# A change to a kernel

A Trainium2 kernel in raw Bass. Each change is traced through the code before it is run; then its result is given, and at the end why.

## The inputs

From the reference program:

~~~python
D_MODEL = 1024
BATCH = 1
SEQ = 1024
DEPTH = 1
DEC_BATCH = 8
DEC_SEQ = 4
PAST_LEN = 512
PAGE_SIZE = 128
NSA_HEADS = 8
NSA_KV_HEADS = 2
NSA_GROUP = NSA_HEADS // NSA_KV_HEADS
NSA_HEAD_DIM = 64
NSA_WIDTH = NSA_HEADS * NSA_HEAD_DIM
NSA_KV_WIDTH = NSA_KV_HEADS * NSA_HEAD_DIM
CMP_BLOCK = 32
CMP_STRIDE = 16
CMP_HIDDEN = 2 * NSA_HEAD_DIM
SEL_BLOCK = 64
SEL_TOPN = 16
WINDOW = 512
GLA_HEADS = 4
GLA_KEY_WIDTH = D_MODEL // 2
GLA_VAL_WIDTH = D_MODEL
GLA_DK = GLA_KEY_WIDTH // GLA_HEADS
GLA_DV = GLA_VAL_WIDTH // GLA_HEADS
GLA_GATE_RANK = 16
GLA_GATE_TAU = 16.0
GLA_CHUNK = 32
Q_BLOCK = 128
NORM_EPS = 1e-6
NEG_INF = -1e30
TINY = 1e-30
FORCE_BONUS = 1e4
IN_SIZES = (NSA_WIDTH, 6 * NSA_KV_WIDTH, 3 * NSA_HEADS, NSA_WIDTH, GLA_KEY_WIDTH, GLA_KEY_WIDTH, GLA_VAL_WIDTH, GLA_GATE_RANK, GLA_VAL_WIDTH, 2 * D_MODEL)
D_IN = NSA_WIDTH * 2 + 6 * NSA_KV_WIDTH + 3 * NSA_HEADS + 2 * GLA_KEY_WIDTH + 2 * GLA_VAL_WIDTH + GLA_GATE_RANK + 2 * D_MODEL
~~~

The reference program's inputs, by name, type and shape:

~~~text
x_prompt: float32 [1, 1024, 1024]
x_sample: float32 [8, 4, 1024]
cache_k_cmp: float32 [1, 40, 128, 2, 64]
cache_v_cmp: float32 [1, 40, 128, 2, 64]
cache_k_slc: float32 [1, 40, 128, 2, 64]
cache_v_slc: float32 [1, 40, 128, 2, 64]
cache_k_win: float32 [1, 8, 512, 2, 64]
cache_v_win: float32 [1, 8, 512, 2, 64]
state_gla: float32 [1, 8, 4, 128, 256]
page_table: int32 [8, 4]
norm_g: float32 [1, 1024]
w_in: float32 [1, 1024, 6952]
phi_k_pe: float32 [1, 32, 64]
phi_k_w1: float32 [1, 2048, 128]
phi_k_w2: float32 [1, 128, 64]
phi_v_pe: float32 [1, 32, 64]
phi_v_w1: float32 [1, 2048, 128]
phi_v_w2: float32 [1, 128, 64]
gla_alpha_up: float32 [1, 16, 512]
gla_alpha_b: float32 [1, 512]
gla_norm_g: float32 [1, 256]
w_branch_a: float32 [1, 512, 1024]
w_branch_b: float32 [1, 1024, 1024]
w_out: float32 [1, 1024, 1024]
final_norm_g: float32 [1024]
~~~

## The kernel

This version passes the check below. Parts that the changes do not touch are left out, as marked.

~~~python
from contextlib import ExitStack
import concourse.bass as bass
from concourse import mybir
F32 = mybir.dt.float32
FR = mybir.dt.float32r
I32 = mybir.dt.int32
ALU = mybir.AluOpType
ACT = mybir.ActivationFunctionType
AX = mybir.AxisListType.X
P = 128
D = 1024
KT = D // P
SEQ = 1024
PT = SEQ // P
DB, DS = 8, 4
ST = DB * DS
TILES = PT + 1
TOK = SEQ + ST
NF = TOK // 3
PAST, PAGE, NPAGES, NPOOL = 512, 128, 4, 40
H, G, R, HD = 8, 2, 4, 64
# ... lines 22 to 25 left out
GH, DK, DV = 4, 128, 256
# ... lines 27 to 36 left out
def hybrid_step(nc, a, outs):
# ... lines 38 to 47 left out
    def sem(name):
        if name not in sem_names:
            sem_names[name] = spare.pop() if spare else ctx.enter_context(
                nc.semaphore(name if stage == 0 else f"{name}_{stage}"))
        return sem_names[name]
# ... lines 53 to 63 left out
        def link(ins):
            link_count[name] = link_count.get(name, 0) + 1
            ins.then_inc(s, 1)
            eng.wait_ge(s, link_count[name])
        return link
    with ctx:
        ps = ctx.enter_context(nc.psum_tensor("ps", [P, 8, 512], F32))
        ident = at("ident", [P, P], 0)
# ... lines 72 to 76 left out
        HH = 7232
        hH = at("hH", [P, KT, TOK], HH, FR)
        hL = at("hL", [P, KT, TOK], HH + 33792, FR)
        RING = HH + 67584
# ... lines 81 to 87 left out
        NP = 44
# ... lines 89 to 127 left out
        FIRST = len(tiles)
# ... lines 129 to 139 left out
        class Ring:
            def __init__(self, tiles, raw, wH, wL, nraw, whole):
                self.tiles, self.raw, self.wH, self.wL, self.nraw, self.whole = tiles, raw, wH, wL, nraw, whole
            def load(self, eng, c):
                if c >= self.nraw:
                    eng.wait_ge(sem("w_low"), c - self.nraw + 1)
                self.start(eng, c)
# ... lines 147 to 154 left out
            def high(self, act, c):
                self.loaded(act, c)
                if c >= 2:
                    self.tile_done(act, c - 2)
                    act.wait_ge(sem("w_low"), c - 1)
                n = self.tiles[c].kt * self.tiles[c].m
                nc.scalar.activation(self.wH[:, c % 2, 0:n], self.raw[:, c % self.nraw, 0:n], ACT.Copy)\
                    .then_inc(sem("w_high"), 1)
# ... lines 163 to 174 left out
            def products(self, c, n, bank, xH, xL, k0=0, k1=KT):
                t = self.tiles[c]
                for k in range(k0, min(k1, t.kt)):
                    for i, (w, x) in enumerate(((self.wH, xH), (self.wH, xL), (self.wL, xH))):
                        mm = nc.tensor.matmul(ps[0:t.m, bank, 0:NF], w[:, c % 2, t.m * k:t.m * k + t.m],
                                              x[:, k, NF * n:NF * n + NF], start=(k == 0 and i == 0),
                                              stop=(k == t.kt - 1 and i == 2))
                return mm
        ring = Ring(tiles, raw, wH, wL, 3, FIRST)
# ... lines 184 to 190 left out
        NSTG = 5
# ... lines 192 to 213 left out
        NU = 3 * NP
# ... lines 215 to 224 left out
        def slot_stored(eng, u):
            if u >= NSTG:
                eng.wait_ge(sem(f"p_stored{u % NSTG}"), 16 * (u // NSTG))
# ... lines 228 to 231 left out
        def pe_units(pe, count=1):
            for u in units("pe", count):
# ... lines 234 to 238 left out
                ring.products(c, n, bank, hH, hL).then_inc(sem("u_done"), 1)
        def act_units(act, count=1):
            for u in units("act", count):
# ... lines 242 to 245 left out
                nc.scalar.activation(stg[:, u % NSTG, :], ps[:, bank, 0:NF], func,
                                     scale=DK ** -0.5 if t.kind == "gq" else 1.0).then_inc(sem("f_act"), 1)
                if n == 2 and c + 2 < NT:
                    ring.high(act, c + 2)
        def dve_units(dve, count=1):
            for u in units("dve", count):
                c, n, t, bank = unit_of(u)
                if t.kind in ("za", "zb"):
                    dve.wait_ge(sem("f_act"), u + 1)
                    z, x = stg[:, u % NSTG, :], ps[:, bank, 0:NF]
# ... lines 256 to 261 left out
                if n == 2 and c + 2 < NT:
                    ring.low(dve, c + 2)
        def sp_units(sp, count=1):
            for u in units("sp", count):
                c, n, t, bank = unit_of(u)
                if n == 0 and c + 3 < NT:
                    ring.load(sp, c + 3)
                unit_out(sp, u)
                sp.dma_start(p_spill[c - FIRST][:, NF * n:NF * n + NF], stg[:, u % NSTG, :])\
# ... lines 271 to 277 stand in the diff
            @block.tensor
            def _(pe):
                def turn_x(t):
# ... lines 281 to 287 stand in the diff
                                                 x_all[0:n, t, P * k:P * k + P], ident[0:n, 0:n])
                    mm.then_inc(sem("xT_done"), 1)
                def tile(c):
# ... lines 291 to 294 left out
                    for n in range(3):
                        mm = ring.products(c, n, 3 * (c % 2) + n, hH, hL)
                        if n < 2:
                            for t in keys_turned(c)[n:n + 1]:
# ... lines 299 to 322 stand in the diff
                    n = rows_of(t)
                    if t == 0:
# ... lines 325 to 328 left out
                    for j in range(6):
                        mm = nc.tensor.transpose(ps[0:n, 6 + j // 4, P * (j % 4):P * (j % 4) + P],
                                                 fm_tile(j)[:, P * t:P * t + n], ident[:, :])
                    mm.then_inc(sem("tok_done"), 1)
                def turn_gates():
                    for t in range(TILES):
                        n = rows_of(t)
                        mm = nc.tensor.transpose(ps[0:n, 7, 24 * t:24 * t + 24], gaT[0:24, P * t:P * t + n],
                                                 ident[0:24, 0:24])
# ... lines 338 to 347 left out
            def _(pool):
# ... lines 349 to 357 left out
                pool.dma_start(pt_all, a["page_table"].rearrange("b g -> (b g)").unsqueeze(0)
                               .to_broadcast([P, DB * NPAGES])).then_inc(sem("table"), 16)
                pool.memset(ssq, 1.0).then_inc(sem("consts"), 1)
                for m in (ident, tri):
                    pool.memset(m[:, :], 0.0 if m is ident else 1.0).then_inc(sem("consts0"), 1)
# ... lines 363 to 384 left out
            def _(dve):
                link = linker(dve, "dve_link")
                def variance(i):
                    t0, t1 = norm_groups[i]
                    dve.wait_ge(sem("squares"), t1)
                    link(nc.vector.tensor_scalar(rstd[:, t0:t1], ssq[:, t0:t1], 1.0 / D, EPS, ALU.mult, ALU.add))
                    dve.sem_inc(sem("var_ready"), 1)
                def normed(i):
                    t0, t1 = norm_groups[i]
                    dve.wait_ge(sem("sd_ready"), i + 1)
                    link(nc.vector.reciprocal(rstd[:, t0:t1], ssq[:, t0:t1]))
                    if i == 0:
                        dve.wait_ge(sem("ng_loaded"), 16)
                    for t in range(t0, t1):
                        n = rows_of(t)
                        nc.vector.scalar_tensor_tensor(out=x_all[0:n, t, :], in0=x_all[0:n, t, :],
                                                       scalar=rstd[0:n, t:t + 1], in1=ngb[0:n, :],
                                                       op0=ALU.mult, op1=ALU.mult).then_inc(sem("xn_ready"), 1)
                def low_of_h(t):
# ... lines 404 to 407 left out
                    nc.vector.tensor_tensor(hL[:, :, c], ps[:, b:b + 2, :].rearrange("p b (k c) -> p (b k) c", c=P)
                                            [:, :, 0:n], hH[:, :, c].bitcast(F32), ALU.subtract)\
                        .then_inc(sem("h_low"), 1)
                variance(0)
                normed(0)
                variance(1)
                normed(1)
                low_of_h(0)
                ring.low(dve, 0)
                low_of_h(1)
# ... lines 418 to 432 stand in the diff
                dve.wait_ge(sem("pbase"), 4)
                for q in range(NPAGES):
# ... lines 435 to 438 left out
                    link(nc.vector.tensor_tensor(idx[rr, :], idx[rr, :], pbase[rr, :].to_broadcast([32, DB]), ALU.add))
                dve.sem_inc(sem("idx_ready"), 1)
                for c in range(FIRST):
# ... lines 442 to 445 left out
                    ring.low(dve, c + 2)
# ... lines 447 to 449 left out
            def _(act):
                def squares(i):
                    for t in range(*norm_groups[i]):
                        n = rows_of(t)
                        act.wait_ge(sem(f"x_loaded{t}"), 16)
                        if t >= 1:
                            act.wait_ge(sem("squares"), t)
                        nc.scalar.activation(junk1[0:n, 0:D], x_all[0:n, t, :], ACT.Square,
                                             accum_out=ssq[0:n, t:t + 1]).then_inc(sem("squares"), 1)
                def root(i):
                    t0, t1 = norm_groups[i]
                    act.wait_ge(sem("var_ready"), i + 1)
                    act.wait_ge(sem("squares"), t1)
                    nc.scalar.activation(ssq[:, t0:t1], rstd[:, t0:t1], ACT.Sqrt).then_inc(sem("sd_ready"), 1)
                def high_of_h(t):
# ... lines 465 to 467 left out
                    nc.scalar.activation(hH[:, :, P * t:P * t + n],
# ... lines 469 to 471 left out
                squares(0)
                root(0)
                squares(1)
                root(1)
                high_of_h(0)
                ring.high(act, 0)
                high_of_h(1)
# ... lines 479 to 493 stand in the diff
                for c in range(FIRST):
                    for t in keys_turned(c):
# ... lines 496 to 498 left out
                    ring.high(act, c + 2)
# ... lines 500 to 510 left out
                nc.scalar.activation(gate[0:ST, PT, :], ps[0:ST, 7, 24 * PT:24 * PT + 24], ACT.Sigmoid)\
# ... lines 512 to 514 left out
            def _(sp):
# ... lines 516 to 523 left out
                ring.load(sp, 0)
                load_x(3)
                load_x(4)
                ring.load(sp, 1)
# ... lines 528 to 563 left out
        cleared = retire("w1_loaded")
# ... lines 565 to 573 left out
        with nc.Block() as block:
            @block.tensor
            def _(pe):
# ... lines 577 to 588 left out
                def hidden(st):
                    kv, half = divmod(st, 2)
# ... lines 591 to 654 left out
            def _(pool):
                pool.memset(kc[:, :, :, :], 0.0).then_inc(sem("kc_zero"), 1)
                for s in cleared:
                    pool.sem_clear(s)
# ... lines 659 to 689 left out
            def _(dve):
                link = linker(dve, "dve_link")
                prompt, batches = regroup(nc.vector.tensor_copy, 0, "dve")
                def silu(st):
                    kv, half = divmod(st, 2)
# ... lines 695 to 755 left out
            def _(act):
                copy = lambda dst, src: nc.scalar.activation(dst, src, ACT.Copy)
                prompt, batches = regroup(copy, 1, "act")
                def activations(st):
                    kv, half = divmod(st, 2)
# ... lines 761 to 786 left out
            def _(sp):
                for kv in range(2):
                    sp.dma_start(w2[:, kv, :], a[("phi_k_w2", "phi_v_w2")[kv]][0]).then_inc(sem("w2_loaded"), 16)
                sp.wait_ge(sem("gate_spilled"), 16 * DB)
# ... lines 791 to 797 left out
        cleared = retire()
# ... lines 799 to 815 left out
        ZU = [(0, 2), (1, 2)] + [(gp, br) for gp in range(2) for br in range(2)]
        PU = [(gp, br) for gp, br in ZU if br < 2]
        def fetch_pages(eng, n, which, dst):
# ... lines 819 to 821 left out
            elif n >= 2:
                eng.wait_ge(sem("z_av"), ZU.index(PU[n - 2]) + 1)
# ... lines 824 to 849 left out
        with nc.Block() as block:
            @block.tensor
            def _(pe):
# ... lines 853 to 909 left out
                def values(n, m, c, w):
# ... lines 911 to 920 left out
                    for k in range(w):
                        first = c + k == 0
                        last = m == last_cut(n) and k == w - 1
# ... lines 924 to 955 left out
            def _(pool):
                link = linker(pool, "pool_link")
                for s in cleared:
                    pool.sem_clear(s)
# ... lines 960 to 994 left out
            def _(dve):
# ... lines 996 to 1039 left out
                def score(n, m, c, w):
# ... lines 1041 to 1107 left out
            def _(act):
                copy = lambda dst, src: nc.scalar.activation(dst, src, ACT.Copy)
# ... lines 1110 to 1114 left out
                def cmp_copy(i):
# ... lines 1116 to 1118 left out
                    copy(pPT[:, i % 2, 0, :], ps[:, 4 + i % 2, :]).then_inc(sem("cmp_pT"), 1)
# ... lines 1120 to 1146 left out
                def copies(n, m, c, w):
# ... lines 1148 to 1150 left out
                    copy(pPT[:, m % NPT, 0, 0:P * w], ps[:, 4, 0:P * w]).then_inc(sem("pT_act"), 1)
                    if c == 0 and closes(n - 1):
                        spread((n - 1) // 4)
                def spread(j):
# ... lines 1155 to 1157 left out
                    copy(tmp[:, j % 2, :], ps[:, 4, :]).then_inc(sem("w_copied"), 1)
# ... lines 1159 to 1177 left out
        cleared = retire()
        kp = [at("kp0", [P, 4, 512], RING), at("kp1", [P, 4, 512], HH)]
        vp = at("vp", [P, 2, 4, 512], HH + 8192)
# ... lines 1181 to 1192 left out
        def copy_keys(act, u):
            u2 = PU.index(ZU[u])
            for b in range(NB):
                act.wait_ge(sem("kpT_done"), NB * u2 + b + 1)
                if b == 0 and u2 >= 2:
                    act.wait_ge(sem("z_qk"), u - 1)
                nc.scalar.activation(kpT[:, u2 % 2, b, :], ps[:, 4 + b % 2, :], ACT.Copy).then_inc(sem("kpT_copied"), 1)
# ... lines 1200 to 1223 left out
        S = at("S", [P, 3, DV], 150592)
# ... lines 1225 to 1227 left out
        zero = at("zero", [P, 512], 192736, FR)
        gjunk = at("gjunk", [P, DV], 194784)
        Km = at("Km", [P, 2, P], 195808)
        gss, grs = small[:, 64:100], small[:, 100:136]
# ... lines 1232 to 1235 left out
        oN = at("oN", [ST, 512], 186048)
# ... lines 1237 to 1261 left out
        mring = Ring(merges, m_raw, m_wH, m_wL, 2, 2 * KT)
# ... lines 1263 to 1280 left out
        def load_item(eng, i):
            before = [j for j in range(i) if slots[j] == slots[i]]
            if before:
                consumed(eng, before[-1])
            eng.dma_start(zt[slots[i]][:, :], spill_of(*items[i])).then_inc(sem(f"zt_loaded{slots[i]}"), 16)
# ... lines 1286 to 1336 left out
        def minus_abs(dve, h):
            dve.wait_ge(sem("zl_copied"), h + 1)
            nc.vector.scalar_tensor_tensor(out=ls[:, :], in0=zl[:, :], scalar=-1.0, in1=zl[:, :],
                                           op0=ALU.mult, op1=ALU.min).then_inc(sem("minus_abs"), 1)
        def log_sigmoid(dve, link, h):
            dve.wait_ge(sem("log1p_ready"), h + 1)
            link(nc.vector.scalar_tensor_tensor(out=zl[:, :], in0=zl[:, :], scalar=0.0, in1=ls[:, :],
                                                op0=ALU.min, op1=ALU.subtract))
        def sums(dve, h):
            if h == 0:
                dve.wait_ge(sem("g_reset"), 1)
            if h >= 1:
                dve.wait_ge(sem("from_act"), 3 * h)
            nc.vector.tensor_tensor_scan(bsum[:, :], reset[:, :], zl[:, :], 0.0, ALU.mult, ALU.add)\
                .then_inc(sem("to_act"), 1)
# ... lines 1352 to 1357 left out
        def queries(dve, link, h):
            dve.wait_ge(sem("from_act"), 3 * h + 1)
            dve.wait_ge(sem("qk_loaded"), 32 * (h + 1))
            link(tt(qd[h % 2][:, :], rq[:, 0, :], eb[:, :], ALU.mult))
            link(nc.vector.tensor_copy(ebs[:, h % 2, :], eb[:, SEQ:TOK]))
        def keys(dve, link, h):
            dve.wait_ge(sem("from_act"), 3 * h + 2)
            link(tt(kt[h % 2][:, :], rq[:, 1, :], ls[:, :], ALU.mult))
# ... lines 1366 to 1386 left out
        def tail_sums(h):
            i = h % 2
            scaled(W4[i][:, :, :].rearrange("p t (c i) -> p t c i", c=4), kt[i], h, 0, 12, 4).then_inc(sem("tails_ready"), 1)
        def inputs(h):
            i = h % 2
            scaled(by_chunk(qi[i]), qd[i], h, 0, 0, 4).then_inc(sem("qi_ready"), 1)
        def gates_out(act, h):
# ... lines 1394 to 1404 left out
        def log1p(act, h):
            act.wait_ge(sem("minus_abs"), h + 1)
            nc.scalar.activation(ls[:, :], ls[:, :], ACT.Exp).then_inc(sem("act_link"), 1)
            act.wait_ge(sem("act_link"), h + 1)
            nc.scalar.activation(ls[:, :], ls[:, :], ACT.Ln, bias=1.0).then_inc(sem("log1p_ready"), 1)
# ... lines 1410 to 1431 left out
        def load_qk(sp, h):
            if h >= 1:
                sp.wait_ge(sem("raw_read"), h)
            for j, kind in enumerate(("gq", "gk")):
                sp.dma_start(rq[:, j, :], spill_of(kind, h)).then_inc(sem("qk_loaded"), 16)
        with nc.Block() as block:
            @block.tensor
            def _(pe):
                def turn_pages(u):
# ... lines 1441 to 1452 left out
                def scores(u):
# ... lines 1454 to 1459 left out
                    for b in range(NB):
# ... lines 1461 to 1464 left out
                        else:
                            nc.tensor.matmul(ps[rows, 0, 0:PAST], q, kpT[:, u2 % 2, b, :], start=True, stop=True)
                            mm = nc.tensor.matmul(ps[rows, 1, 0:ST], q, kT[:, br, SEQ:TOK], start=True, stop=True)
                    mm.then_inc(sem("z_qk"), 1)
                def turn_probs(u):
                    gp, br = ZU[u]
# ... lines 1471 to 1474 left out
                    if br == 2:
                        mm = nc.tensor.transpose(ps[0:NCS, 7, 0:P], zP[:, u % 2, 0:NCS], ident[:, :])
                    else:
                        for j in range(4):
                            nc.tensor.transpose(ps[:, 7, P * j:P * j + P], zP[:, u % 2, P * j:P * j + P], ident[:, :])
                        mm = nc.tensor.transpose(ps[0:ST, 6, 2 * P:3 * P], zP[:, u % 2, PAST:NK], ident[:, :])
                    mm.then_inc(sem("zPT_done"), 1)
                def values(u):
                    gp, br = ZU[u]
# ... lines 1484 to 1489 left out
                    else:
                        u2 = PU.index(ZU[u])
                        pe.wait_ge(sem(f"vp_loaded{u2 % 2}"), 16 * NB * (u2 // 2 + 1))
                        for j in range(5):
                            for b in range(NB):
                                rows = slice(32 * b, 32 * b + 32)
                                if j < 4:
                                    mm = nc.tensor.matmul(ps[rows, 6, 0:P], zPT[:, j, rows],
                                                          vp[:, u2 % 2, b, P * j:P * j + P], start=(j == 0), stop=False)
                                else:
                                    mm = nc.tensor.matmul(ps[rows, 6, 0:P], zPT[0:ST, 4, rows],
# ... lines 1501 to 1510 stand in the diff
                        scores(u + 1)
                    values(u)
# ... lines 1513 to 1516 left out
                    elif u == 1:
                        turn_v(pe, 0, 2)
# ... lines 1519 to 1525 stand in the diff
                gates(pe, 2)
            @block.gpsimd
            def _(pool):
# ... lines 1529 to 1531 left out
                link(nc.gpsimd.iota(zx[:, PAST:NK].rearrange("p (b t) -> p b t", t=DS), pattern=[[0, DB], [-1, DS]],
# ... lines 1533 to 1545 left out
                    link(nc.gpsimd.tensor_tensor(zbias[:, gp, 1, :], zbias[:, gp, 0, :], zm[:, :], ALU.add))
                    pool.sem_inc(sem("z_bias"), 1)
# ... lines 1548 to 1560 stand in the diff
                link(nc.gpsimd.affine_select(out=tris[:, :].rearrange("p (b t) -> p b t", t=DS),
                                             in_=tris[:, :].rearrange("p (b t) -> p b t", t=DS), compare_op=ALU.is_ge,
                                             fill=0.0, base=0, pattern=[[-DS, DB], [0, DS]], channel_multiplier=1))
# ... lines 1564 to 1571 stand in the diff
                link(nc.vector.memset(orow[:, :, :], 0.0))
                def score(u):
                    gp, br = ZU[u]
                    nk = NCS if br == 2 else NK
                    dve.wait_ge(sem("z_qk"), u + 1)
                    if u >= 2:
                        dve.wait_ge(sem("z_probs"), u - 1)
                        dve.wait_ge(sem("z_bias"), u - 1)
                    nc.vector.tensor_tensor_reduce(
                        zS[:, u % 2, 0:nk], ps[:, 0:2, :].rearrange("p a c -> p (a c)")[:, 0:nk],
                        zcb if br == 2 else zbias[:, gp, br, :], 1.0, 3e38, ALU.add, ALU.min, zmin[u % 2])\
                        .then_inc(sem("z_scored"), 1)
                def copy_probs(u):
                    br = ZU[u][1]
                    dve.wait_ge(sem("zPT_done"), u + 1)
                    if u >= 1:
                        dve.wait_ge(sem("z_av"), u)
                    if br == 2:
                        nc.vector.tensor_copy(zPT[0:NCS, 0, :], ps[0:NCS, 7, 0:P]).then_inc(sem("zPT_copied"), 1)
                    else:
                        link(nc.vector.tensor_copy(zPT[:, 0:4, :].rearrange("p j c -> p (j c)"), ps[:, 7, :]))
                        nc.vector.tensor_copy(zPT[0:ST, 4, :], ps[0:ST, 6, 2 * P:3 * P]).then_inc(sem("zPT_copied"), 1)
                def output(u):
                    gp, br = ZU[u]
# ... lines 1596 to 1604 left out
                                                        in1=orow[:, gp, :], op0=ALU.mult, op1=ALU.add))
                    nc.vector.scalar_tensor_tensor(out=orow[:, gp, :], in0=ps[:, 6, HD:P], scalar=w1,
# ... lines 1607 to 1647 stand in the diff
                copy = lambda dst, src: nc.scalar.activation(dst, src, ACT.Copy)
                def probs(u):
                    br = ZU[u][1]
# ... lines 1651 to 1653 left out
                        act.wait_ge(sem("zPT_done"), u - 1)
                        act.wait_ge(sem("z_out"), u - 1)
# ... lines 1656 to 1680 stand in the diff
                sp.dma_start(aup[32:48, :], a["gla_alpha_up"][0]).then_inc(sem("aup_loaded"), 16)
                for n in range(NSTG):
                    sp.wait_ge(sem(f"p_stored{n}"), 16 * ((NU - n + NSTG - 1) // NSTG))
                load_v(sp, 0)
                fetch_pages(sp, 1, "k", kp[1][:, :, :])
                load_qk(sp, 0)
                fetch_pages(sp, 1, "v", vp[:, 1, :, :])
                sp.dma_start(o_spill[:, R - 1, :], oTn[:, R - 1, :]).then_inc(sem("o_spilled"), 16)
                fetch_pages(sp, 3, "k", kp[1][:, :, :])
                fetch_pages(sp, 3, "v", vp[:, 1, :, :])
# ... lines 1691 to 1693 left out
                for gp in range(2):
                    sp.wait_ge(sem("z_out"), max(u for u, unit in enumerate(ZU) if unit[0] == gp) + 1)
                    sp.dma_start(orow_spill[NB * gp:NB * gp + NB].rearrange("b x t d -> (b x t) d"), orow[:, gp, :])\
                        .then_inc(sem("orow_spilled"), 16)
        spare.extend(cleared)
        cleared = retire("zl_part", "zl_copied", "minus_abs", "log1p_ready", "to_act", "from_act", "act_link", "raw_read",
                         "elem_done", "tails_ready", "qi_ready", "g_done", "gv_done", "gv_copied", "v_loaded", "qk_loaded")
        with nc.Block() as block:
            @block.tensor
            def _(pe):
# ... lines 1704 to 1718 left out
                def core(h):
                    i = h % 2
# ... lines 1721 to 1728 stand in the diff
                            mm = diagonal_products(h, t)
                        mm.then_inc(sem("at_done"), 1)
                    pe.wait_ge(sem("tails_ready"), h + 1)
                    pe.wait_ge(sem("sS_ready"), DB * h)
                    for t in range(PT):
                        mm = nc.tensor.transpose(ps[:, 2 + t // 4, P * (t % 4):P * (t % 4) + P], W4[i][:, t, :], ident[:, :])
# ... lines 1735 to 1742 left out
                    pe.wait_ge(sem("k4_copied"), 2 * h + 2)
                    for t in range(3):
# ... lines 1745 to 1750 stand in the diff
                        elif h >= 1:
                            pe.wait_ge(sem("go_copied"), ncore * h)
# ... lines 1753 to 1758 left out
                        mm.then_inc(sem("go_done"), 1)
                        if t + 3 < PT:
# ... lines 1761 to 1772 stand in the diff
                    pe.wait_ge(sem("S_ready"), PT * (h + 1))
                    for x in range(4):
                        nc.tensor.matmul(ps[32 * x:32 * x + ST, 3, 0:P], kt[i][:, SEQ:TOK], ident[:, :], start=True, stop=True)
                    nc.tensor.matmul(ps[0:ST, 3, 2 * P:2 * P + ST], ki[i][:, SEQ:TOK], qd[i][:, SEQ:TOK],
# ... lines 1777 to 1780 left out
                    for q in range(2):
# ... lines 1782 to 1786 left out
                        for x in range(4):
                            b = 4 * q + x
                            mm = nc.tensor.matmul(ps[32 * x:32 * x + DS, 6, c], ATs[:, DS * b:DS * b + DS],
                                                  vh[i][0:ST, PT, :], start=False, stop=True)
                    mm.then_inc(sem("go_done"), 1)
                    pe.wait_ge(sem("go_copied"), ncore * h + PT)
                    for q in range(2):
                        for x in range(4):
                            rows = slice(32 * x, 32 * x + ST)
                            mm = nc.tensor.matmul(ps[:, (3, 4, 5, 7)[x], DV * q:DV * q + DV], Km[rows, q, :], vh[i][rows, PT, :],
                                                  start=True, stop=True)
                    mm.then_inc(sem("su_done"), 1)
# ... lines 1799 to 1828 left out
                pe.wait_ge(sem("sS_ready"), DB * GH)
# ... lines 1830 to 1834 left out
                def out_products(t, half, bank, ks):
                    n = rows_of(t)
                    for k in ks:
                        tok = slice(P * t, P * t + n)
                        for i, (m, w) in enumerate(((mixH[:, k, tok], woH), (mixH[:, k, tok], woL), (mixL[k][:, tok], woH))):
                            mm = nc.tensor.matmul(ps[0:n, bank, :], m, w[half][:, k, :],
# ... lines 1841 to 1855 left out
                for n, t in enumerate(order):
# ... lines 1857 to 1860 left out
                    if n == TILES - 1:
                        mm.then_inc(sem("y_half"), 1)
# ... lines 1863 to 1870 stand in the diff
                    pool.wait_ge(sem(f"oF_loaded{r}"), 16)
                    nc.gpsimd.tensor_tensor(oF[:, r, 0:SEQ], oF[:, r, 0:SEQ], zaF[:, r, 0:SEQ], ALU.mult)\
                        .then_inc(sem("o_gated"), 1)
                def o_rest(r):
                    pool.wait_ge(sem("o_high"), r + 1)
                    nc.gpsimd.tensor_tensor(oL[:, r, :], oF[:, r, :], oH[:, r, :].bitcast(F32), ALU.subtract)\
                        .then_inc(sem("o_low"), 1)
                def normed(h):
                    pool.wait_ge(sem("g_rstd"), 1 if h + 1 < GH else 2)
                    nc.gpsimd.tensor_tensor(ogv[:, 0:PT, h, :], ogv[:, 0:PT, h, :],
# ... lines 1881 to 1891 stand in the diff
            def _(dve):
# ... lines 1893 to 1912 left out
                def sample(h):
# ... lines 1914 to 1916 left out
                    tt(ATs[:, :], ps[0:ST, 3, 2 * P:2 * P + ST], tris[:, :], ALU.mult).then_inc(sem("sA_ready"), 1)
                def sample_states(h):
                    dve.wait_ge(sem("su_done"), h + 1)
                    for b in range(DB):
                        nc.vector.scalar_tensor_tensor(out=S0[:, b, :], in0=S0[:, b, :],
                                                       scalar=ebs[:, h % 2, DS * b + DS - 1:DS * b + DS],
                                                       in1=ps[:, (3, 4, 5, 7)[b % 4], DV * (b // 4):DV * (b // 4) + DV],
                                                       op0=ALU.mult, op1=ALU.add).then_inc(sem("sS_ready"), 1)
                def variance(i):
                    part = norm_parts[i]
                    link(nc.vector.tensor_scalar(part(grv), part(gsv), 1.0 / DV, EPS, ALU.mult, ALU.add))
                    dve.sem_inc(sem("g_var"), 1)
# ... lines 1929 to 1932 left out
                def gate_samples():
                    dve.wait_ge(sem("zaF_loaded"), 16)
                    dve.wait_ge(sem("oS_done"), 1)
                    for r in range(R):
                        nc.vector.tensor_tensor(oF[:, r, SEQ:TOK], ps[:, 1, ST * r:ST * r + ST], zaF[:, r, SEQ:TOK],
                                                ALU.mult).then_inc(sem("oS_gated"), 1)
# ... lines 1939 to 1944 stand in the diff
                    if next1:
                        queries(dve, link, h + 1)
                    masked(h, 1)
                    if next1:
                        keys(dve, link, h + 1)
# ... lines 1950 to 1952 left out
                    if next2:
                        minus_abs(dve, h + 2)
# ... lines 1955 to 1968 stand in the diff
                    state(h, 5)
                    if not next1:
                        mring.low(dve, 0)
                    state(h, 6)
                    if next2:
                        sums(dve, h + 2)
                    elif not next1:
                        mring.low(dve, 1)
                    state(h, 7)
                    sample(h)
                    if next2:
# ... lines 1980 to 1990 stand in the diff
                    z = z_of("zb", f)
# ... lines 1992 to 2002 left out
                variance(1)
                for c in range(KT):
                    if c == 5:
                        dve.wait_ge(sem("sgla_stored"), 8 * DB * GH)
# ... lines 2007 to 2013 left out
                    if c == 0:
                        inverse_sd(1)
                        dve.wait_ge(sem("g_squares"), variance_after[1])
                        variance(2)
                        inverse_sd(2)
                        dve.wait_ge(sem("g_rstd"), 3)
                        nc.vector.tensor_tensor(ogv[0:ST, PT, :, :], ogv[0:ST, PT, :, :],
                                                grv[0:ST, PT, :].unsqueeze(2).to_broadcast([ST, GH, DV]), ALU.mult)\
                            .then_inc(sem("sample_normed"), 1)
                        dve.wait_ge(sem("og_moved"), 16 * DB * GH)
# ... lines 2024 to 2079 left out
                for n in range(TILES):
                    y_add(n)
# ... lines 2082 to 2088 stand in the diff
                        .then_inc(sem("k4_copied"), 1)
                squares = 0
                def square(h, t):
                    nonlocal squares
                    n = rows_of(t)
                    if squares >= 1:
                        act.wait_ge(sem("g_squares"), squares)
                    nc.scalar.activation(gjunk[0:n, :], og[0:n, t, DV * h:DV * h + DV], ACT.Square,
                                         accum_out=gss[0:n, GH * t + h:GH * t + h + 1]).then_inc(sem("g_squares"), 1)
                    squares += 1
                def output(h, t):
                    act.wait_ge(sem("go_done"), ncore * h + t + 1)
                    nc.scalar.activation(og[:, t, DV * h:DV * h + DV], ps[:, 6 + t % 2, 0:DV], ACT.Copy)\
                        .then_inc(sem("go_copied"), 1)
                    if h + 1 < GH:
                        act.wait_ge(sem("go_copied"), ncore * h + t + 1)
                        square(h, t)
# ... lines 2106 to 2109 left out
                def o_high(r):
                    act.wait_ge(sem("o_gated"), r + 1)
                    act.wait_ge(sem("oS_gated"), r + 1)
                    nc.scalar.activation(oH[:, r, :], oF[:, r, :], ACT.Copy).then_inc(sem("o_high"), 1)
# ... lines 2114 to 2116 left out
                def sample_square(h):
                    act.wait_ge(sem("og_moved"), 16 * DB * (h + 1))
                    square(h, PT)
                for h in range(GH):
                    next1, next2 = h + 1 < GH, h + 2 < GH
                    if next1:
# ... lines 2123 to 2127 left out
                    for t in range(PT):
                        output(h, t)
                        if next1 and t < NV:
                            turned(act, h + 1, t)
# ... lines 2132 to 2141 stand in the diff
                        gates_out(act, EARLY)
                    sample_output(h)
# ... lines 2144 to 2149 left out
                for c in range(KT):
# ... lines 2151 to 2153 left out
                    mring.high(act, c + 2)
                for f in range(KT):
                    if f + 2 < KT:
                        mring.high(act, KT + f + 2)
# ... lines 2158 to 2188 left out
            def _(sp):
                def load_state(h):
                    if h >= 1:
                        sp.wait_ge(sem("sgla_stored"), 8 * DB * h)
                    sp.dma_start(S0[:, :, :], a["state_gla"][0, :, h].rearrange("b k v -> k b v")).then_inc(sem("S0_loaded"), 16)
                load_state(0)
                for h in range(GH):
# ... lines 2196 to 2198 left out
                    if h == 0:
                        sp.wait_ge(sem("orow_spilled"), 32)
                        for b in range(DB):
                            for g in range(G):
                                sp.dma_start(oN[DS * b:DS * b + DS, :].rearrange("t (r g d) -> t g r d", r=R, g=G)[:, g],
                                             orow_spill[b, R * g:R * g + R].rearrange("r t d -> t r d"))\
                                    .then_inc(sem("oN_loaded"), 16)
# ... lines 2206 to 2217 left out
                    sp.wait_ge(sem("go_copied"), ncore * (h + 1))
                    for b in range(DB):
# ... lines 2220 to 2230 stand in the diff
                        load_item(sp, 2)
                        mring.load(sp, 2)
                    for b in range(0, DB, 2):
                        sp.wait_ge(sem("sS_ready"), DB * h + b + 2)
                        sp.dma_start(s_gla[0, b:b + 2, h].rearrange("b k v -> k b v"), S0[:, b:b + 2, :])\
# ... lines 2236 to 2241 stand in the diff
                    while loads < c:
                        mring.load(sp, loads)
                        loads += 1
                for i in range(3, len(items)):
                    load_item(sp, i)
# ... lines 2247 to 2249 left out
                    elif kind == "mb":
# ... lines 2251 to 2285 left out
                sp.wait_ge(sem("sgla_stored"), 8 * DB * GH)
# ... lines 2287 to 2308 left out
~~~

## The check

Each version is built for the chip and then run in the instruction-level simulator with its race detector on. The run must end, and the outputs must be finite and agree with the reference within bounds. A version can fail by a data race, a semaphore race, a deadlock, NaN or inf, wrong values, a read of memory that it has not written, or a refusal by the build. The simulator fills memory that was never written with NaN and refuses most reads of bytes that still belong to an earlier tile.

## Change 1, to the kernel above

~~~diff
--- before.py
+++ after.py
@@ -271,7 +271,7 @@
                     .then_inc(sem(f"p_stored{u % NSTG}"), 16)
         norm_groups = ((0, 1), (1, 3), (3, 5), (5, 7), (7, TILES))
         def x_bank(t):
-            return 4 if t % 2 == 1 and t < 6 else 6
+            return 6 - 2 * (t % 2)
         def keys_turned(c):
             return range(TILES)[2 * (c - NKEY):2 * (c - NKEY) + 2] if c >= NKEY else range(0)
         with nc.Block() as block:
@@ -281,7 +281,7 @@
                     n = rows_of(t)
                     pe.wait_ge(sem("xn_ready"), t + 1)
                     if t >= 2:
-                        pe.wait_ge(sem("h_low"), t - 1 if t < 7 else t)
+                        pe.wait_ge(sem("h_low"), t - 1)
                     b = x_bank(t)
                     for k in range(KT):
                         mm = nc.tensor.transpose(ps[:, b + k // 4, P * (k % 4):P * (k % 4) + n],
@@ -299,24 +299,27 @@
                                 turn_keys(t)
                     mm.then_inc(sem("f_done"), 1)
                 def first_tiles():
+                    half = KT // 2
                     for t in range(3):
                         turn_x(t)
                     pe.wait_ge(sem("w_low"), 1)
                     pe.wait_ge(sem("h_low"), 3)
-                    ring.products(0, 0, 0, hH, hL)
+                    ring.products(0, 0, 0, hH, hL, 0, half)
                     turn_x(3)
                     turn_x(4)
+                    ring.products(0, 0, 0, hH, hL, half, KT)
+                    turn_x(5)
                     pe.wait_ge(sem("w_low"), 2)
-                    ring.products(1, 0, 3, hH, hL)
-                    turn_x(5)
+                    ring.products(1, 0, 3, hH, hL, 0, half)
+                    turn_x(6)
+                    ring.products(1, 0, 3, hH, hL, half, KT)
+                    turn_x(7)
                     pe.wait_ge(sem("h_low"), 6)
-                    ring.products(0, 1, 1, hH, hL)
-                    turn_x(6)
-                    ring.products(1, 1, 4, hH, hL, 0, KT // 2)
-                    turn_x(7)
-                    ring.products(1, 1, 4, hH, hL, KT // 2, KT)
+                    ring.products(0, 1, 1, hH, hL, 0, half)
                     turn_x(8)
+                    ring.products(0, 1, 1, hH, hL, half, KT)
                     pe.wait_ge(sem("h_low"), TILES)
+                    ring.products(1, 1, 4, hH, hL)
                     ring.products(0, 2, 2, hH, hL).then_inc(sem("f_done"), 1)
                     ring.products(1, 2, 5, hH, hL).then_inc(sem("f_done"), 1)
                 def turn_keys(t):
@@ -418,15 +421,15 @@
                 variance(2)
                 low_of_h(2)
                 normed(2)
+                variance(3)
                 ring.low(dve, 1)
+                normed(3)
                 low_of_h(3)
-                variance(3)
+                variance(4)
                 low_of_h(4)
-                normed(3)
+                normed(4)
                 low_of_h(5)
-                variance(4)
                 low_of_h(6)
-                normed(4)
                 low_of_h(7)
                 low_of_h(8)
                 dve.wait_ge(sem("table"), 16)
@@ -479,15 +482,15 @@
                 squares(2)
                 high_of_h(2)
                 root(2)
+                squares(3)
+                root(3)
                 ring.high(act, 1)
                 high_of_h(3)
-                squares(3)
+                squares(4)
+                root(4)
                 high_of_h(4)
-                root(3)
                 high_of_h(5)
-                squares(4)
                 high_of_h(6)
-                root(4)
                 high_of_h(7)
                 high_of_h(8)
                 act.wait_ge(sem("qscales"), H)
@@ -1501,10 +1504,11 @@
                                                           vtok[0:ST, PT, P * br:P * br + P], start=False, stop=True)
                     mm.then_inc(sem("z_av"), 1)
                 scores(0)
+                turn_pages(2)
                 pe.wait_ge(sem("aup_loaded"), 16)
                 gates(pe, 0)
                 for u in range(len(ZU)):
-                    if u + 1 < len(ZU):
+                    if 2 <= u < len(ZU) - 1:
                         turn_pages(u + 1)
                     turn_probs(u)
                     if u + 1 < len(ZU):
@@ -1519,7 +1523,6 @@
                         turn_v(pe, 0, 3)
                     elif u == 2:
                         turn_v(pe, 0, 4)
-                    elif u == 3:
                         pe.wait_ge(sem("gv_copied"), NV)
                         gates(pe, 1)
                 pe.wait_ge(sem("zl_copied"), 2)
@@ -1548,13 +1551,12 @@
                 selected_bias(0)
                 link(nc.gpsimd.tensor_scalar(zm[:, :], zx[:, :], float(WIN), BIG, ALU.is_ge, ALU.mult))
                 window_bias(0)
-                fetch_pages(pool, 0, "v", vp[:, 0, :, :])
                 link(nc.gpsimd.memset(reset[:, :], 1.0))
                 link(nc.gpsimd.memset(reset[:, 0:SEQ:CH], 0.0))
                 link(nc.gpsimd.memset(reset[:, SEQ:TOK:DS], 0.0))
                 pool.sem_inc(sem("g_reset"), 1)
-                for s in cleared:
-                    pool.sem_clear(s)
+                fetch_pages(pool, 0, "v", vp[:, 0, :, :])
+                fetch_pages(pool, 2, "k", kp[0][:, :, :])
                 nc.gpsimd.memset(dec[:, :, :, :], 1.0).then_inc(sem("g_ones"), 1)
                 nc.gpsimd.tensor_copy(tris[:, :], tri[0:ST, 0:ST]).then_inc(sem("g_ones"), 1)
                 pool.wait_ge(sem("g_ones"), 2)
@@ -1564,8 +1566,13 @@
                 pool.sem_inc(sem("g_masks"), 1)
                 selected_bias(1)
                 window_bias(1)
-                fetch_pages(pool, 2, "k", kp[0][:, :, :])
                 fetch_pages(pool, 2, "v", vp[:, 0, :, :])
+                for s in cleared:
+                    pool.sem_clear(s)
+                for n in range(2):
+                    pool.wait_ge(sem(f"p_stored{n}"), 16 * ((NU - n + NSTG - 1) // NSTG))
+                link(nc.gpsimd.memset(zero[:, :].bitcast(F32), 0.0))
+                link(nc.gpsimd.memset(gss, 1.0))
             @block.vector
             def _(dve):
                 link = linker(dve, "dve_link")
@@ -1607,41 +1614,39 @@
                                                    in1=orow[:, gp, :], op0=ALU.mult, op1=ALU.add)\
                         .then_inc(sem("z_out"), 1)
                     dve.wait_ge(sem("z_out"), u + 1)
-                copy = nc.vector.tensor_copy
                 score(0)
                 copy_probs(0)
                 score(1)
                 output(0)
                 minus_abs(dve, 0)
                 copy_probs(1)
+                score(2)
+                output(1)
                 log_sigmoid(dve, link, 0)
                 sums(dve, 0)
-                score(2)
-                output(1)
                 tails(dve, link, 0)
                 copy_probs(2)
                 score(3)
                 output(2)
-                queries(dve, link, 0)
+                dve.wait_ge(sem("qk_loaded"), 32)
                 keys(dve, link, 0)
+                minus_abs(dve, 1)
                 copy_probs(3)
                 score(4)
                 output(3)
+                queries(dve, link, 0)
+                copy_probs(4)
+                score(5)
+                output(4)
+                log_sigmoid(dve, link, 1)
+                copy_probs(5)
+                sums(dve, 1)
+                output(5)
                 inverses(dve, 0)
                 spans(dve, link, 0)
                 for n in range(NSTG):
                     dve.wait_ge(sem(f"p_stored{n}"), 16 * ((NU - n + NSTG - 1) // NSTG))
                 later_queries(link, 0)
-                copy_probs(4)
-                score(5)
-                output(4)
-                minus_abs(dve, 1)
-                tail_sums(0)
-                inputs(0)
-                copy_probs(5)
-                output(5)
-                log_sigmoid(dve, link, 1)
-                sums(dve, 1)
                 tails(dve, link, 1)
             @block.scalar
             def _(act):
@@ -1656,25 +1661,25 @@
                     nc.scalar.activation(zP[:, u % 2, 0:nk], zS[:, u % 2, 0:nk], ACT.Exp, bias=zmin[u % 2], scale=-1.0,
                                          accum_out=zsum[u % 2]).then_inc(sem("z_probs"), 1)
                 probs(0)
+                copy_keys(act, 2)
                 gates_out(act, 0)
                 probs(1)
-                log1p(act, 0)
                 turned(act, 0, 0)
                 turned(act, 0, 1)
-                copy_keys(act, 2)
+                log1p(act, 0)
                 probs(2)
+                copy_keys(act, 3)
                 turned(act, 0, 2)
                 turned(act, 0, 3)
                 exps(act, 0)
-                copy_keys(act, 3)
                 probs(3)
                 turned(act, 0, 4)
+                gates_out(act, 1)
                 copy_keys(act, 4)
+                log1p(act, 1)
                 probs(4)
-                gates_out(act, 1)
                 copy_keys(act, 5)
                 probs(5)
-                log1p(act, 1)
                 gates_out(act, 2)
             @block.sync
             def _(sp):
@@ -1721,8 +1726,6 @@
                     last = h + 1 == GH
                     pe.wait_ge(sem("elem_done"), h + 1)
                     pe.wait_ge(sem("zl_copied"), EARLY if h == 0 else GH)
-                    if h == 0:
-                        pe.wait_ge(sem("zero_ready"), 1)
                     for j in range(2):
                         nc.tensor.matmul(ps[:, j, :], zero[:, 0:P], zero[:, :], start=True, stop=False)
                         for t in range(4 * j, 4 * j + 4):
@@ -1745,6 +1748,12 @@
                         update(t)
                     pe.wait_ge(sem("at_copied"), 2 * h + 2)
                     pe.wait_ge(sem("qi_ready"), h + 1)
+                    if last:
+                        pe.wait_ge(sem("oN_loaded"), 32 * DB)
+                        for r in range(R):
+                            mm = nc.tensor.transpose(ps[:, 1, ST * r:ST * r + ST], oN[:, P * r:P * r + P],
+                                                     ident[0:ST, 0:ST])
+                        mm.then_inc(sem("oS_done"), 1)
                     for t in range(PT):
                         if t >= 2:
                             pe.wait_ge(sem("go_copied"), ncore * h + t - 1)
@@ -1761,12 +1770,6 @@
                             update(t + 3)
                         if not last and t < NV:
                             turn_v(pe, h + 1, t)
-                        if last and t == 2:
-                            pe.wait_ge(sem("oN_loaded"), 32 * DB)
-                            for r in range(R):
-                                mm = nc.tensor.transpose(ps[:, 1, ST * r:ST * r + ST], oN[:, P * r:P * r + P],
-                                                         ident[0:ST, 0:ST])
-                            mm.then_inc(sem("oS_done"), 1)
                     if h == 0:
                         pe.wait_ge(sem("gv_copied"), NV * 2)
                         gates(pe, EARLY)
@@ -1863,8 +1866,6 @@
                     out_products(t, 1, pairs[n % 4][1], range(KT)).then_inc(sem("y_done"), 1)
             @block.gpsimd
             def _(pool):
-                nc.gpsimd.memset(zero[:, :].bitcast(F32), 0.0).then_inc(sem("zero_ready"), 1)
-                pool.memset(gss, 1.0).then_inc(sem("gss_ones"), 1)
                 for s in cleared:
                     pool.sem_clear(s)
                 def gated(r):
@@ -1881,11 +1882,10 @@
                                             grv[:, 0:PT, h].unsqueeze(2).to_broadcast([P, PT, DV]), ALU.mult)\
                         .then_inc(sem("og_normed"), 1)
                 pool.wait_ge(sem("zaF_loaded"), 16)
-                gated(0)
-                for r in range(1, R):
+                for r in range(R):
                     gated(r)
-                    o_rest(r - 1)
-                o_rest(R - 1)
+                for r in range(R):
+                    o_rest(r)
                 for h in range(GH):
                     normed(h)
             @block.vector
@@ -1939,6 +1939,8 @@
                 own = bass.AP(ident[:, :].tensor, ident[:, :].offset, [ident[:, :].ap[0], [16, 2], [36, 4], [1, DS]])
                 link(nc.vector.tensor_reduce(bmt4[:, :, :], own, AX, ALU.add))
                 link(nc.vector.tensor_reduce(bmt[:, :], bmt4[:, :, :], AX, ALU.add))
+                tail_sums(0)
+                inputs(0)
                 for h in range(GH):
                     next1, next2 = h + 1 < GH, h + 2 < GH
                     masked(h, 0)
@@ -1955,14 +1957,14 @@
                     state(h, 1)
                     if next1:
                         inverses(dve, h + 1)
+                    if not next1:
+                        gate_samples()
                     state(h, 2)
                     if next1:
                         spans(dve, link, h + 1)
                     state(h, 3)
                     if next1:
                         later_queries(link, h + 1)
-                    if not next1:
-                        gate_samples()
                     state(h, 4)
                     if next2:
                         log_sigmoid(dve, link, h + 2)
@@ -1980,11 +1982,12 @@
                         tails(dve, link, h + 2)
                     if next1:
                         tail_sums(h + 1)
+                    sample_states(h)
+                    if next1:
                         inputs(h + 1)
                     if h + 2 == GH:
                         dve.wait_ge(sem("g_squares"), 8 * (GH - 1) + 1)
                         variance(0)
-                    sample_states(h)
                 variance_after = [8 * GH + GH - 1, 8 * GH + GH]
                 def cut(f):
                     staged(dve, "zb", f)
@@ -2082,7 +2085,6 @@
                     y_finish(n)
             @block.scalar
             def _(act):
-                act.wait_ge(sem("gss_ones"), 1)
                 def tail_keys(h, j):
                     act.wait_ge(sem("w4_done"), 2 * h + j + 1)
                     nc.scalar.activation(kt[h % 2][:, 512 * j:512 * j + 512], ps[:, 2 + j, :], ACT.Copy)\
@@ -2132,10 +2134,10 @@
                         if next2 and t == 1:
                             log1p(act, h + 2)
                         if not next1:
-                            if t < 2:
-                                mring.high(act, t)
-                            elif t >= 4:
-                                o_high(t - 4)
+                            if 1 <= t < 5:
+                                o_high(t - 1)
+                            elif 5 <= t < 7:
+                                mring.high(act, t - 5)
                     if h >= 1:
                         sample_square(h - 1)
                     if h == 0:
@@ -2220,11 +2222,6 @@
                         sp.dma_start(og[DS * b:DS * b + DS, PT, DV * h:DV * h + DV],
                                      ogs[32 * (b % 4):32 * (b % 4) + DS, h % 2, DV * (b // 4):DV * (b // 4) + DV])\
                             .then_inc(sem("og_moved"), 16)
-                    if h + 2 == GH:
-                        sp.wait_ge(sem("su_done"), h + 1)
-                        mring.load(sp, 0)
-                        mring.load(sp, 1)
-                        load_item(sp, 0)
                     if h + 1 == GH:
                         sp.wait_ge(sem("su_done"), GH)
                         load_item(sp, 1)
@@ -2236,6 +2233,10 @@
                             .then_inc(sem("sgla_stored"), 16)
                     if h + 1 < GH:
                         load_state(h + 1)
+                    if h + 2 == GH:
+                        mring.load(sp, 0)
+                        mring.load(sp, 1)
+                        load_item(sp, 0)
                 loads = 3
                 def load_to(c):
                     nonlocal loads
~~~

### Trace

1. Hunks in order.
- `x_bank` becomes 6 for even t and 4 for odd t. The `h_low` wait becomes t-1 throughout.
- `first_tiles` splits products in banks 0, 3 and 1 around `turn_x`. Bank 4 runs whole, after `h_low` = TILES.
- DVE and ACT move `variance`/`normed` and `squares`/`root` for groups 3 and 4 earlier.
- PE page block: `turn_pages(2)` moves ahead of the loop and `gates(pe, 1)` moves from u=3 to u=2.
- Pool: page fetches and clears move, and memsets of `zero` and `gss` arrive behind `p_stored0/1`.
- DVE and ACT page work is reordered. `keys(0)` precedes `queries(0)`, `sums(1)` precedes `inverses(0)`, and `tail_sums(0)`/`inputs(0)` go to the next block.
- Last block: `zero_ready` and `gss_ones` are removed. The `oN` transposes into bank 1, `gate_samples`, `o_high` and `inputs(h+1)` move, as do the `mring` high passes and first loads.

2. Does the PSUM reuse in the first block hold? `turn_x(t)` fills banks b and b+1. t=2 writes 6,7 after `h_low` >= 1 (tile 0, same banks). t=5 writes 4,5 after >= 4 (tile 3). t=7 writes 4,5 after >= 6 (tile 5), and t=8 writes 6,7 after >= 7 (tile 6). `low_of_h` subtracts `hH`, so ACT's high read of the same banks comes first. Bank 4 product (1,1) and bank 5 product (1,2) follow `h_low` >= TILES, so tile 7 has been read. Closed.

3. Do the split products accumulate correctly? `start=(k == 0 and i == 0)` fires only in the first half and `stop` only at k=7. The `turn_x` calls in between use banks 4 to 7, while the open groups are in 0, 3 and 1. No zero region is shared. NF is 352: n=0 needs tiles 0-2 (`h_low` 3), n=1 reaches token 703, tiles 2-5 (`h_low` 6), and n=2 waits for all nine.

4. Can the norm order deadlock? DVE `variance(3)` needs `squares` >= 7. ACT's `squares(3)` follows `root(2)`, which needs only `variance(2)`. `root(3)` needs `var_ready` 4, issued before DVE's `ring.low(dve, 1)`. `ring.high(act, 1)` then supplies that low pass. DVE `low_of_h(3)` needs `high_of_h(3)`, next on ACT, and `turn_x(3)`, allowed by `xn_ready` 4. `variance(4)` and `root(4)` meet after it, and `normed(4)` supplies tiles 7 and 8. `turn_x(8)` is issued after `turn_x(6)`. No cycle appears.

5. Is each page unit turned once? ZU has six units and pages are u=2 to 5. The early call covers 2; the guard `2 <= u < len(ZU) - 1` gives 3, 4, 5. ACT copies unit 2 right after `probs(0)`, whose score came from `scores(0)`, issued before the page turn. `copy_keys(4)` waits `z_qk` >= 3 and `copy_keys(5)` waits >= 4, both issued earlier.

6. Does `gates(pe, 1)` at u=2 block? Its `gv_copied` >= NV needs `turned(act, 0, 4)`, which follows `probs(3)`. PE has already issued `scores(3)` in that trip, and DVE reaches `score(3)` after `copy_probs(2)`. `probs(3)` also needs `z_out` >= 2, from `output(1)`. `exps(0)` needs `sums(0)` and `tails(0)`, both ahead of `copy_probs(2)`. Then `gates_out(act, 1)` runs before `copy_keys(4)`, and DVE's `minus_abs(dve, 1)` precedes `log1p(act, 1)`. The `turn_v` waits are left out. With a single buffer, `turn_v(pe, 0, 3)` would stand before the page turn that `copy_keys(3)` needs, while `turned(act, 0, 2)` now follows it. No printed wait shows that.

7. Does `keys` before `queries` lose a wait? `keys` waits only `from_act` 2; the new `dve.wait_ge(sem("qk_loaded"), 32)` stands in front, covering both DMAs. `keys` is linked, so `minus_abs(dve, 1)` may overwrite `ls`. `queries` reads `eb`, and this block runs no `exps(act, 1)`. What of `rq`? `load_qk(sp, 1)` waits `raw_read` 1. If the end of `keys` sends `raw_read` and SP loads head 1 in this block, the load can race with the later read of `rq[:, 0, :]` in `queries(0)`. Both the increment and the SP lines after the last fetch are left out, so this stays open.

8. Does `sums(1)` disturb head 0? It waits `from_act` >= 3, so ACT's head-0 exponentials are done with `bsum`. `tails(1)` still follows `later_queries(link, 0)`. The bodies of `inverses` and `spans` are left out.

9. Are the pool moves ordered? `g_reset` is earlier, before DVE `sums(0)`. The page-2 key fetch may wait on unit 2's turns, which need no later pool work. `z_bias` for group 1 follows, ahead of the value fetch's wait on `z_av` 3. The clears concern retired names that join `spare` only after the block, so their lateness is harmless.

10. Are the `zero` and `gss` writes safe? `zero` spans 192736 to 194784. The waits on slots 0 and 1 use the same final counts as SP, and only a full DMA count means landed data. Whether just these slots overlap depends on an address left out. Both memsets are linked and the block ends before PE and ACT use them, which covers the removed `zero_ready` and `gss_ones`.

11. Does the `oN` transpose into bank 1 clash? It follows `at_copied` 2h+2, so both `at` banks are read. `oN_loaded` 32·8=256 matches 16 DMAs of 16. `gate_samples` follows `state(h, 1)`, whose update PE issued earlier.

12. Does the ACT and DVE order at the last head hold? `o_high` runs r=0..3 at t=1..4. Pool issues all `gated` first, so `o_gated` does not depend on `o_high`. `mring.high` 0 and 1 run at t=5 and 6; DVE's lows follow `state(h, 5)` and `state(h, 6)`, leaving PE the states for those outputs. Whether `oH` aliases a live buffer at t=1 is left out.

13. Are the SP loads and `sample_states` still ordered? The removed `su_done` wait is covered by `sS_ready` reaching DB·h+8, since `sample_states` itself waits `su_done`. `inputs(h+1)` after `sample_states(h)` delays `qi_ready`, needed by the next core.

14. Weighing: every printed chain closes. The riskiest new access is the late `queries(0)` read of `rq`, whose load is closed by the added `qk_loaded` wait but whose overwrite rests on hidden lines. Next is the early `zero` memset, closed by `p_stored0/1` as far as the print shows. The forecast is a pass, with a data race as the main alternative.

Verdict before the run: it passes the check (chance of passing: 60 in 100).

### Result

The version passed the check. It also gave the right result on a Trainium2 chip.

## Why change 1 passed

A near version failed with a data race:

~~~text
RaceCondition: Single-core race (core 0)
READ(ls_10814) without proper synchronization with prior op WRITE(ls_10814) which is Activation instruction #590, but this READ is only synchronized with Activation instructions through #588.
Prior Instruction I-11609 : ACT Activation wait:S[act_link_3]>=2 out=[dt.float32@ls_10814_set:[[1056, 128], [1, 1056]]] in=[dt.float32@ls_10814_set:[[1056, 128], [1, 1056]], 1, 1, 0] func=ActivationFunctionType.Ln  update:S[log1p_ready_3]++1
[cut]
~~~

From that version to this one:

~~~diff
--- before.py
+++ after.py
@@ -1629,4 +1629,6 @@
                 score(3)
                 output(2)
+                dve.wait_ge(sem("qk_loaded"), 32)
+                keys(dve, link, 0)
                 minus_abs(dve, 1)
                 copy_probs(3)
@@ -1634,5 +1636,4 @@
                 output(3)
                 queries(dve, link, 0)
-                keys(dve, link, 0)
                 copy_probs(4)
                 score(5)
~~~

The easiest break is the shared buffer `ls`. For head 0, `keys` reads it in `link(tt(kt[h % 2][:, :], rq[:, 1, :], ls[:, :], ALU.mult))`. For head 1, `minus_abs(dve, 1)` writes the same buffer, and `log1p(act, 1)` then writes it with Exp and with Ln.

This version issues the linked `keys(dve, link, 0)` first. The link wait completes that read before `minus_abs(dve, 1)` starts. `log1p` waits `act.wait_ge(sem("minus_abs"), h + 1)`, so both ACT writes follow the read too. The added `dve.wait_ge(sem("qk_loaded"), 32)` covers the q/k loads that `queries` used to wait for ahead of `keys`.

The near version put `keys` after `minus_abs(dve, 1)`. Its message names an Activation Ln writing `ls` with `wait:S[act_link_3]>=2`, which is head 1's Ln, and a READ synchronized only through an earlier Activation instruction. The reader is not printed; it is likely the moved `keys(dve, link, 0)`, whose `from_act` wait of 2 does not cover that Ln. Even if ordered, that read would find head 1's data.

The deciding rule comes from the code, with the message in support: head 0's last read of `ls` must finish before head 1's first write.

The trace in hindsight. The forecast was right. The deciding step is 7: "`keys` is linked, so `minus_abs(dve, 1)` may overwrite `ls`", which is the read-before-write order that the near version breaks. Step 6 adds that `minus_abs(dve, 1)` precedes `log1p(act, 1)`.

Step 14 ranked the `rq` read as riskiest and did not name `ls` there.

Steps 6, 7, 8, 10 and 12 rested in part on left-out lines. The pass leaves no race found by the simulator on `rq`, `zero` or `oH`, and no deadlock from the `turn_v` order; the chip's one right result agrees but does not prove each order.

To carry over. When work for the next head is pulled ahead of work for the current one on a single scratch buffer, check that the current head's last read completes before the next head's first write, and that the engine rewriting the buffer waits on something after that read.
